# A change to a kernel

A Trainium2 kernel in raw Bass. Each change is traced through the code before it is run; then its result is given, and at the end why.

## The inputs

From the reference program:

~~~python
D_MODEL = 1024
BATCH = 1
SEQ = 256
DEPTH = 2
HEAD_DIM = 64
H_A = 8
KV_RANK = 128
H_IDX = 8
D_IDX = 64
TOPK_MAX = 256
H_B = 8
Q_BLOCK = 128
N_BUCKETS = 32
T5_MAX_DIST = 128
G_C = 8
CHUNK = 128
C_WIDTH = G_C * HEAD_DIM
G_D = 8
D_WIDTH = G_D * HEAD_DIM
CONV_W = 3
D_FF = 2816
N_EVEN = (DEPTH + 1) // 2
N_ODD = DEPTH // 2
ALPHA = (2.0 * DEPTH) ** 0.25
BETA = (8.0 * DEPTH) ** -0.25
LN_EPS = 1e-5
EVEN_WIDTHS = (H_A * HEAD_DIM, KV_RANK, H_IDX * D_IDX, D_IDX, H_IDX,
               H_B * HEAD_DIM, H_B * HEAD_DIM, H_B * HEAD_DIM, H_B)
ODD_WIDTHS = (C_WIDTH, C_WIDTH, D_WIDTH, D_WIDTH, D_WIDTH)
EVEN_PROJ = sum(EVEN_WIDTHS)
ODD_PROJ = sum(ODD_WIDTHS)
EVEN_MIX = H_A * HEAD_DIM + H_B * HEAD_DIM
ODD_MIX = C_WIDTH + D_WIDTH
F32 = jnp.float32
N_MIXERS = 4
GRID_W = 64
MEM_LEN = 256
NORM_EPS = 1e-6
ATT_HEADS = 16
ATT_KV_HEADS = 4
ATT_HEAD_DIM = D_MODEL // ATT_HEADS
ATT_Q_W = ATT_HEADS * ATT_HEAD_DIM
ATT_KV_W = ATT_KV_HEADS * ATT_HEAD_DIM
WINDOW = 128
def setup_inputs(seed=0):
    out = dict(first_inputs(seed))
    for name, value in second_inputs(seed + 1).items():
        if name != "x":
            out[name + "_2"] = value
    return out
def setup_inputs(seed=0):
    import zlib
    import numpy as np
    out = dict(_drawn_inputs(seed))
    spreads = {}
    factors = {'od_sgu_g': 25.086,
     'a_sink_2': 8.0,
     'b_lb_logits_2': 8.0,
     'ffn_conv_b_2': 3.322,
     'od_sgu_b': 2.695}
    for name, (base, spread) in spreads.items():
        noise = np.random.default_rng([zlib.crc32(name.encode()), seed]).standard_normal(out[name].shape)
        drawn = base * np.exp(spread * noise) if base else spread * noise
        out[name] = jnp.asarray(drawn.astype(out[name].dtype))
    for name, factor in factors.items():
        out[name] = (out[name] * factor).astype(out[name].dtype)
    return out
~~~

## The kernel

This version passes the check below. Parts that the changes do not touch are left out, as marked.

~~~python
from contextlib import ExitStack
import numpy as np
import concourse.bass as bass
from concourse import mybir
F32 = mybir.dt.float32
F32R = mybir.dt.float32r
BF16 = mybir.dt.bfloat16
I32 = mybir.dt.int32
ALU = mybir.AluOpType
ACT = mybir.ActivationFunctionType
AX = mybir.AxisListType
ALPHA = 4.0 ** 0.25
# ... lines 13 to 26 left out
        up, down = ("up1", "down1") if kind == 1 else ("up2", "down2")
# ... lines 28 to 69 left out
SCHED, FIRST, FILL = schedule()
NTILE = len(SCHED)
SPLIT = [m for m in range(NTILE) if SCHED[m][0][:3] != "mem"]
PLACE = {m: i for i, m in enumerate(SPLIT)}
DONE = [0] * NTILE
# ... lines 75 to 77 left out
    DONE[_m] = _n
for _m in range(NTILE - 2, -1, -1):
    if SCHED[_m][3] == 0:
        DONE[_m] = DONE[_m + 1]
# ... lines 82 to 85 left out
LAST = [FIRST["ev_o"] + 3, ffn_down(0, 10), FIRST["od_o"] + 3, ffn_down(1, 10),
# ... lines 87 to 94 left out
NEXT = [l + len(f) + 1 for l, f in zip(LAST, FILL)]
MS0 = {"even": 0, 0: 8, "odd": 30, 1: 38, "window": 60, 2: 72, "hgrn": 94, 3: 106}
CC = {}
# ... lines 98 to 103 left out
PC = {}
# ... lines 105 to 112 left out
        self.sem, self.n = sem, 0
    def up(self):
        self.n += 1
        return self.sem
# ... lines 117 to 130 left out
def program(nc, T, out):
    with ExitStack() as ctx:
        pe, ve, ac, po, sp = nc.tensor, nc.vector, nc.scalar, nc.gpsimd, nc.sync
# ... lines 134 to 142 left out
        XS = sb("XS", [128, 8, 512], F32R)
        MS = sb("MS", [128, 12, 512], F32R)
# ... lines 145 to 155 left out
        bank = [ctx.enter_context(nc.psum_tensor(f"ps{i}", [128, 512], F32)) for i in range(8)]
        accs = [[bank[0], bank[1]], [bank[2], bank[3]]]
# ... lines 158 to 161 left out
        MEM = ar[:, ARENA - 2048:ARENA].rearrange("p (k t) -> p k t", k=8)
        MK = [ar[:, a:a + 1024] for a in (8240, 10306)]
        MV = [ar[:, a + 1024:a + 2048] for a in (8240, 10306)]
        def C(name, rows=128):
            a, b = CC[name]
            return cc[0:rows, a:b]
# ... lines 168 to 180 left out
        w_hi, w_lo_p, w_lo_v, w_done = sem("w_hi"), sem("w_lo_p"), sem("w_lo_v"), sem("w_done")
        dv, aa, pp = mark("dv"), mark("aa"), mark("pp")
# ... lines 183 to 191 left out
        ms_hi, ms_lo = mark("ms_hi"), mark("ms_lo")
# ... lines 193 to 214 left out
        def high_part(m):
            if m in PLACE:
                p, w = PLACE[m], SCHED[m][2]
                if m == 0:
                    ac.wait_ge(d_w0, 16)
                    ac.activation(whi[0][:, 0:1024], raw[0][:, 0:1024], ACT.Copy).then_inc(w_hi0)
                    landed(ac, 0)
                    ac.activation(whi[0][:, 1024:2048], raw[0][:, 1024:2048], ACT.Copy).then_inc(w_hi)
                    return
                landed(ac, m)
                if p >= NSPLIT:
                    ac.wait_ge(w_done, DONE[SPLIT[p - NSPLIT]])
                ac.activation(parts_of(m)[0][:, 0:w], raw[m % NRAW][:, 0:w], ACT.Copy).then_inc(w_hi)
# ... lines 228 to 235 left out
        def low_part_dve(m):
            if m in PLACE and (not POOLT[m] or SHARED[m]):
                r, (hi, lo), w = raw[m % NRAW], parts_of(m), SCHED[m][2]
                if m == 0:
                    a, b = slice(0, 1024), slice(1024, 2048)
                    ve.wait_ge(w_hi0, 1)
                    ve.tensor_tensor(lo[:, a], r[:, a], hi[:, a].bitcast(F32), ALU.subtract).then_inc(w_lo0)
                    ve.wait_ge(w_hi, 1)
                    ve.tensor_tensor(lo[:, b], r[:, b], hi[:, b].bitcast(F32), ALU.subtract).then_inc(w_lo_v)
# ... lines 245 to 247 left out
                ve.tensor_tensor(lo[:, c], r[:, c], hi[:, c].bitcast(F32), ALU.subtract).then_inc(w_lo_v)
        ahead = {"act": 0, "pool": 0, "dve": 0, "sp": 0}
        def act_weights(m):
            while ahead["act"] <= min(m, NTILE - 1):
                high_part(ahead["act"])
                ahead["act"] += 1
# ... lines 254 to 257 left out
        def dve_weights(m):
            while ahead["dve"] <= min(m, NTILE - 1):
                low_part_dve(ahead["dve"])
                ahead["dve"] += 1
# ... lines 262 to 265 left out
        def weights(m):
            if POOLT[m]:
                pe.wait_ge(w_lo_p, LOP[m])
            if not POOLT[m] or SHARED[m]:
                pe.wait_ge(w_lo_v, LOV[m])
            return parts_of(m)
        def project(m, o, ready=None, blocks=(0, 1)):
            S = XS
            if m == 0:
                pe.wait_ge(w_lo0, 1)
                hi, lo = parts_of(0)
            else:
                hi, lo = weights(m)
            for i in blocks[:SCHED[m][2] // 1024]:
                d = o[:, 256 * i:256 * i + 256]
                if m == 0 and i == 1:
                    weights(0)
                for k in range(8):
                    if ready and i == 0:
                        ready(k)
                    c = slice(1024 * i + 128 * k, 1024 * i + 128 * k + 128)
                    pe.matmul(d, hi[:, c], S[:, k, 0:256], start=(k == 0), stop=False)
                    pe.matmul(d, hi[:, c], S[:, k, 256:512], start=False, stop=False)
                    last = pe.matmul(d, lo[:, c], S[:, k, 0:256], start=False, stop=(k == 7))
            if blocks[-1] == 1:
                last.then_inc(w_done)
        def accumulate(tiles, S, ks, n, accs, ready, first, last):
            per = 2048 // n
            c = min(n, 512)
            times = SCHED[tiles[-1]][3]
            got = [(i,) + parts_of(m) for i, m in enumerate(tiles)]
            seen = -1
            whole = list(range((n + 511) // 512))
            for tt in range(2):
                if times < 4:
                    parts = [(got, whole)]
                elif tt == 0:
                    parts = [(got[:-1], whole), (got[-1:], [0]), (got[-1:], [1])]
                else:
                    parts = [(got, [0]), (got, [1])]
                for some, hs in parts:
                    for i, hi, lo in some:
                        if i > seen:
                            weights(tiles[i])
                            seen = i
                        for j in range(per):
                            k = ks[i * per + j]
                            ready(k, tt)
                            sh = S[:, k, 128 * tt:128 * tt + 128]
                            sl = S[:, k, 256 + 128 * tt:384 + 128 * tt]
                            begin = first and i == 0 and j == 0
                            end = last and i == len(got) - 1 and j == per - 1
                            for p, (x, w) in enumerate(((sh, hi), (sh, lo), (sl, hi))):
                                for h in hs:
                                    ins = pe.matmul(accs[tt][h][:, 0:c], x, w[:, n * j + c * h:n * j + c * h + c],
                                                    start=(begin and p == 0), stop=(end and p == 2))
                    if times == 4 and len(hs) == 1:
                        ins.then_inc(w_done)
                if times == 2 or (times == 1 and tt == 1):
                    ins.then_inc(w_done)
        def output(m0, K, ready):
            n = K // 2
            for i in range(n - 2):
                accumulate([m0 + i], MS, [2 * i, 2 * i + 1], 1024, accs, ready, i == 0, False)
            accumulate([m0 + n - 2, m0 + n - 1], MS, list(range(K - 4, K)), 1024, accs, ready, False, True)
        def ms_ready(base, place=lambda k: k):
            return lambda k, tt: pe.wait_ge(ms_lo.sem, base + place(k) + 1)
        def xs_both(n):
            def ready(k):
                if k % 4 == 0:
                    pe.wait_ge(xs0.sem, 2 * n + k // 4 + 1)
                    pe.wait_ge(xs1.sem, 2 * n + k // 4 + 1)
            return ready
        def xs_half(n):
            return lambda k, tt: pe.wait_ge((xs1 if tt else xs0).sem, 2 * n + (2 if tt else k // 4 + 1))
        def no_wait(k, tt=0):
            return None
        def ms_high(chunk, src):
            ac.activation(MS[:, chunk, 0:256], src, ACT.Copy).then_inc(ms_hi.up())
        def ms_low(chunk, src):
            ve.wait_ge(ms_hi.sem, ms_lo.n + 1)
            ve.tensor_tensor(MS[:, chunk, 256:512], src, MS[:, chunk, 0:256].bitcast(F32),
                             ALU.subtract).then_inc(ms_lo.up())
        def root_dve(dst, src, scale, eps):
            ve.wait_ge(dv.sem, dv.n)
            ve.tensor_scalar(dst, src, scale, eps, ALU.mult, ALU.add).then_inc(nv.up())
# ... lines 352 to 356 left out
        def newton(dst, src, scale, eps, between=lambda: None):
            n = src.shape[1]
            a, b, y = nw[:, 0:n], nw[:, 16:16 + n], dst
            ve.tensor_scalar(a, src, scale, eps, ALU.mult, ALU.add).then_inc(dv.up())
# ... lines 361 to 386 left out
        def norm_pe(n):
# ... lines 388 to 390 left out
            for tt in range(2):
                for f, i, j in CUTS[n][tt]:
                    fill_pe(n, f, i, j)
                for q in range(2):
# ... lines 395 to 399 left out
                    for i in range(4):
                        k = 4 * q + i
                        last = pe.transpose(o[:, 128 * i:128 * i + 128], rows[:, tt, 128 * k:128 * k + 128], ident)
                    last.then_inc(tp.up())
# ... lines 404 to 407 left out
        def fill_pe(n, f, first, end):
# ... lines 409 to 415 left out
            for x in range(first, end):
                if name == "mem_k":
                    b, k = x // 8, x % 8
                    last = pe.matmul(key_bank(n)[:, 256 * b:256 * b + 256], w[:, 1024 * b + 128 * k:1024 * b + 128 * k + 128],
                                     MEM[:, k, :], start=(k == 0), stop=(k == 7))
                else:
                    tt, k = x // 4, x % 4
                    alone = n != 5
                    last = pe.matmul(bank[6 + tt][:, :], MEM[:, 4 * (i % 2) + k, 128 * tt:128 * tt + 128],
                                     w[:, 512 * k:512 * k + 512], start=(k == 0 and (alone or f == 0)),
                                     stop=(k == 3 and (alone or f == 1)))
            if end == (16 if name == "mem_k" else 8):
                last.then_inc(w_done)
        def fill_act(n):
            for f, m in enumerate(FILL[n]):
                name, i = SCHED[m][0], SCHED[m][1]
                if name == "mem_k":
                    ac.wait_ge(w_done, DONE[m])
                    ac.activation(MK[i // 2][:, 512 * (i % 2):512 * (i % 2) + 512], key_bank(n)[:, :], ACT.Copy).then_inc(f_out.up())
                elif i in (0, 3):
                    ac.wait_ge(w_done, DONE[m])
                    for tt in range(2):
                        ac.activation(MV[i // 2][:, 512 * tt:512 * tt + 512], bank[6 + tt][:, :], ACT.Copy).then_inc(f_out.up())
        def fill_dve(n):
            if n == 3:
                ve.wait_ge(w_done, DONE[FILL[n][0]])
# ... lines 442 to 452 left out
        def xs_act(n, tt):
            for q in range(2):
                hi, lo, bv = xs_views(tt, q)
                ac.wait_ge(tp.sem, 4 * n + 2 * tt + q + 1)
                ac.activation(hi, bv, ACT.Copy).then_inc(xh.up())
        def xs_dve(n, tt):
            for q in range(2):
                hi, lo, bv = xs_views(tt, q)
                ve.wait_ge(xh.sem, 4 * n + 2 * tt + q + 1)
                ve.tensor_tensor(lo, bv, hi.bitcast(F32), ALU.subtract).then_inc((xs1 if tt else xs0).up())
        def layer_norm_dve(n, tt):
            o = 32 * tt
            for h in range(2):
                c = half_rows(h)
                ve.wait_ge(w_done, acc_done(n, tt, h))
# ... lines 468 to 503 left out
        def residual_dve(n, tt):
            def gained(h):
                c = half_rows(h)
                ve.tensor_tensor(yb[:, tt, c], accs[tt][h][:, :], gb[:, 0, c], ALU.mult).then_inc(dv.up())
# ... lines 508 to 550 left out
        def norm_act(n):
# ... lines 552 to 555 left out
            if n == 0:
                ac.wait_ge(g_tp.sem, 1)
                ac.activation(gp[0:32, 0:128], bank[7][0:32, 0:128], ACT.Copy).then_inc(g_cp.up())
# ... lines 559 to 615 left out
        def mem_pe():
            pe.wait_ge(b_out.sem, 8)
            for q in range(4):
                for tt in range(2):
                    pe.wait_ge(m_rw.sem, tt + 1)
                    for i in range(2):
                        k = 2 * q + i
                        last = pe.transpose(bank[q][:, 256 * i + 128 * tt:256 * i + 128 * tt + 128],
                                            gb[:, tt, 128 * k:128 * k + 128], ident)
                last.then_inc(m_tp.up())
        def prelude_pe():
            pe.wait_ge(d_id, 16)
            for tt in range(2):
                pe.wait_ge(d_x[tt], 16)
                for q in range(2):
                    o = bank[x_bank[tt][q]]
                    for i in range(4):
                        k = 4 * q + i
                        last = pe.transpose(o[:, 128 * i:128 * i + 128], xn[:, tt, 128 * k:128 * k + 128], ident)
                    last.then_inc(x_tp.up())
# ... lines 636 to 638 left out
        def prelude_act():
            for tt in range(2):
                for q in range(2):
                    hi, lo, bv = x_views(tt, q)
                    ac.wait_ge(x_tp.sem, 2 * tt + q + 1)
                    ac.activation(hi, bv, ACT.Copy).then_inc(x_hi.up())
            act_weights(1)
        def mem_act():
            ac.wait_ge(d_pc, 16)
            for k in range(8):
                ac.wait_ge(m_tp.sem, k // 2 + 1)
                ac.activation(MEM[:, k, :], bank[k // 2][:, 256 * (k % 2):256 * (k % 2) + 256], ACT.Copy,
                              scale=col("memg", k)).then_inc(m_ev.up())
# ... lines 652 to 655 left out
        def prelude_dve():
            ve.memset(mhalf, -0.5).then_inc(half.up())
            for tt in range(2):
                for q in range(2):
                    hi, lo, bv = x_views(tt, q)
                    ve.wait_ge(x_hi.sem, 2 * tt + q + 1)
                    ve.tensor_tensor(lo, bv, hi.bitcast(F32), ALU.subtract).then_inc(x_lo.up())
# ... lines 663 to 687 left out
        def top_pe(h, base, s, score):
            if h >= 2:
                pe.wait_ge(a_ex.sem, base + h - 1)
            score(s[h % 2]).then_inc(a_sc.up())
        def turn_pe(h, base, t, P, pairs):
            pe.wait_ge(a_nm.sem, base + h + 1)
            if h >= 2:
                pe.wait_ge(a_pt[h % 2].sem, (base + h) // 2)
            p = P[h % len(P)]
            for a, b in pairs:
                last = pe.transpose(t[h % 2][:, b:b + 128], p[:, a:a + 128], ident)
            last.then_inc(a_tn.up())
        def turned_pe(h, base):
            pe.wait_ge(a_pt[h % 2].sem, (base + h) // 2 + 1)
        def top_dve(h, base, s, NM, segs, sink=None):
            nm = NM[h % 4]
            ve.wait_ge(a_sc.sem, base + h + 1)
# ... lines 705 to 715 left out
        def soft_act(h, base, s, P, NM, segs, sink=None):
            nm, p = NM[h % 4], P[h % len(P)]
            ac.wait_ge(a_mx.sem, base + h + 1)
            if h >= len(P):
                ac.wait_ge(a_tn.sem, base + h - len(P) + 1)
# ... lines 721 to 725 left out
        def normal_dve(h, base, P, NM, segs, sink=None):
            nm, p = NM[h % 4], P[h % len(P)]
            ve.wait_ge(a_ex.sem, base + h + 1)
# ... lines 729 to 736 left out
        def copy_act(h, base, t, PT, n):
            if h % 2 == 0:
                ac.wait_ge(a_tn.sem, base + h + 1)
                if h >= 2:
                    ac.wait_ge(a_va.sem, base + h - 1)
                ac.activation(PT[0][:, 0:n], t[0][:, 0:n], ACT.Copy).then_inc(a_pt[0].up())
        def copy_dve(h, base, t, PT, n):
            if h % 2:
                ve.wait_ge(a_tn.sem, base + h + 1)
                if h >= 2:
                    ve.wait_ge(a_va.sem, base + h - 1)
                ve.tensor_copy(PT[1][:, 0:n], t[1][:, 0:n]).then_inc(a_pt[1].up())
        R = Arena(ar)
# ... lines 750 to 757 left out
        S = R(384)
# ... lines 759 to 761 left out
        MB = R(192).bitcast(BF16)
# ... lines 763 to 781 left out
        def even_pe():
# ... lines 783 to 816 left out
            accumulate([ev_], XS, [0, 1, 2, 3], 512, acc, no_wait, True, False)
            accumulate([ev_ + 1], XS, [4, 5, 6, 7], 512, acc, no_wait, False, True)
# ... lines 819 to 853 left out
        def score_b(o, h):
            c = 256 * h
            pe.wait_ge(e_ac.sem, max(AT_QB[h // 2], AT_KB[h // 2]))
            for tt in range(2):
                a, b = esegs[tt]
                pe.matmul(o[:, a:b], QX[:, c + 128 * tt:c + 128 * tt + 128], KX[:, c:c + b - a], start=True, stop=False)
                last = pe.matmul(o[:, b - 128:b], identb, cmb, start=False, stop=True)
            return last
        def pair_free(p):
            if p == 0:
                pe.wait_ge(e_ac.sem, 16)
            if p >= 2:
                pe.wait_ge(ms_lo.sem, E0 + p - 1)
# ... lines 867 to 885 left out
        def score_a(o, h):
# ... lines 887 to 891 left out
            for tt in range(2):
# ... lines 893 to 895 left out
                last = pe.matmul(o[:, a:b], identb, MB[:, a:b], start=False, stop=True)
# ... lines 897 to 914 left out
        def even_act():
            def out_of(m, i, dst, scale=1.0):
                ac.wait_ge(w_done, DONE[m])
                b = bank[4 + [0, 1, 2, 0, 1, 2, 3, 0, 0, 0, 3, 3][m - ea]]
                ac.activation(dst, b[:, 256 * i:256 * i + 256], ACT.Copy, scale=scale).then_inc(e_ac.up())
            def heads_of(m, i, dst, c, scale=1.0):
                ac.wait_ge(w_done, DONE[m])
                b = bank[4 + [0, 1, 2, 0, 1, 2, 3, 0, 0, 0, 3, 3][m - ea]]
                for r in range(2):
                    p = slice(64 * r, 64 * r + 64)
                    ins = ac.activation(dst[p, 512 * c + 256 * r:512 * c + 256 * r + 256], b[p, 256 * i:256 * i + 256], ACT.Copy,
                                        scale=scale)
# ... lines 927 to 933 left out
            for j in range(2):
# ... lines 935 to 937 left out
                ac.wait_ge(w_done, DONE[ea + 1 + j])
                ac.activation(QI[:, 512 * j:512 * j + 512], bank[5 + j][:, :], ACT.Copy, scale=0.125).then_inc(e_ac.up())
# ... lines 940 to 951 left out
            ac.activation(FW[z, :], FW[z, :], ACT.Exp, scale=-1.0).then_inc(aa.up())
# ... lines 953 to 962 left out
            for tt in range(2):
                ac.wait_ge(w_done, DONE[ev_ + 1] - 1 + tt)
                ac.activation(VB[:, 512 * tt:512 * tt + 512], bank[tt][:, :], ACT.Copy).then_inc(e_ac.up())
# ... lines 966 to 968 left out
            for i in range(-2, 22):
# ... lines 970 to 981 left out
                if i == 1:
                    ac.wait_ge(w_done, DONE[eb + 1])
                    ac.activation(QA[:, 256:768], bank[7][:, :], ACT.Copy).then_inc(e_ac.up())
# ... lines 985 to 988 left out
                if 0 <= i - 6 < 8:
# ... lines 990 to 993 left out
                    ac.activation(QL[h % 3], bank[7][:, 0:256], ACT.Copy, scale=0.125).then_inc(e_ql.up())
# ... lines 995 to 998 left out
        def even_dve():
# ... lines 1000 to 1018 left out
            ve.tensor_tensor(S[:, 0:128], S[:, 0:128], C("cmf"), ALU.add).then_inc(dv.up())
            ve.tensor_tensor(S[:, 256:384], S[:, 256:384], C("cmf"), ALU.add).then_inc(dv.up())
# ... lines 1021 to 1039 left out
            ve.tensor_tensor_scan(FW[z, :], C("ones", 104), FZ[z, :], 0.0, ALU.mult, ALU.add).then_inc(dv.up())
# ... lines 1041 to 1097 left out
        R = Arena(ar)
# ... lines 1099 to 1122 left out
        def ffn_act(k):
            act_weights(ffn_up(k, 1) + 1)
            for j in range(22):
# ... lines 1126 to 1128 left out
                ac.wait_ge(w_done, DONE[t])
# ... lines 1130 to 1135 left out
                else:
                    ac.activation(g[:, 0:256], o[:, 0:256], ACT.Identity, scale=w[1],
# ... lines 1138 to 1145 left out
            act_weights(NEXT[2 * k + 1])
        def ffn_dve(k):
            dve_weights(ffn_up(k, 1) + 1)
            for j in range(22):
# ... lines 1150 to 1173 left out
                dve_weights(t + 3)
                ms_low(j % 6, h)
                if j % 2 and 0 < j // 2 < 9:
                    dve_weights(t + 4)
            dve_weights(NEXT[2 * k + 1] - (k == 1))
        def ffn_pool(k):
            pool_weights(NEXT[2 * k + 1])
        def ffn_sp(k):
# ... lines 1182 to 1185 left out
            sp_weights(NEXT[2 * k + 1])
        R = Arena(ar)
        VG, XC = R(1024), R(1024)
        GN, SW = R(512), R(1024)
        MSR = MS[:, :, :].rearrange("p c t -> p (c t)")
        XH, XL, WH, WL = MSR[:, 4096:5120], MSR[:, 5120:6144], MSR[:, 2048:3072], MSR[:, 3072:4096]
# ... lines 1192 to 1202 left out
        M0 = MS0["odd"]
        def odd_pe():
            accumulate([ov], XS, [0, 1, 2, 3], 512, [[bank[0]], [bank[1]]], xs_half(1), True, False)
            accumulate([ov + 1], XS, [4, 5, 6, 7], 512, [[bank[0]], [bank[1]]], xs_half(1), False, True)
            project(ot, bank[4])
            project(ot + 1, bank[5])
            filled(1)
            project(ot + 2, bank[6])
            project(ot + 3, bank[7])
            pe.wait_ge(o_u.sem, 1)
            project(ot + 4, bank[4])
            pe.wait_ge(o_u.sem, 2)
            project(ot + 5, bank[5])
            pe.wait_ge(o_wl.sem, 2)
            pe.wait_ge(d_sb, 16)
            for c in range(4):
                o = bank[[6, 7, 4, 5][c]]
                pe.wait_ge(o_z.sem, c + 1)
                pe.matmul(o[:, :].rearrange("p (t n) -> p t n", t=2), C("ones", 1)[:, 0:128],
                          SB[:, 256 * c:256 * c + 256].unsqueeze(1).to_broadcast([1, 2, 256]), start=True, stop=False)
                w = slice(256 * c, 256 * c + 256)
                for tt in range(2):
# ... lines 1225 to 1228 left out
                    last = pe.matmul(d, XH[:, x], WL[:, w], start=False, stop=(tt == 1))
                last.then_inc(o_mx.up())
            for j in range(2):
                pe.wait_ge(o_x.sem, j + 1)
                project(ot + 6 + j, bank[6 + j])
            output(oo, 8, ms_ready(M0))
        def odd_act():
            act_weights(ov + 3)
            for tt in range(2):
                ac.wait_ge(w_done, DONE[ov + 1] - 1 + tt)
                ac.activation(VG[:, 512 * tt:512 * tt + 512], bank[tt][:, :], ACT.Gelu_apprx_tanh).then_inc(o_vg.up())
            for j in range(2):
                act_weights(ot + j + 2)
                ac.wait_ge(w_done, DONE[ot + j])
# ... lines 1243 to 1246 left out
            ac.activation(WH, SW, ACT.Copy).then_inc(o_wh.up())
            for i in range(4):
                act_weights(ot + i + 4)
                if i == 1:
                    ac.wait_ge(o_vn.sem, 1)
                    ac.activation(XH, XC, ACT.Copy).then_inc(o_xh.up())
                ac.wait_ge(w_done, DONE[ot + 2 + i])
                if i >= 2:
                    ac.wait_ge(o_z.sem, i - 1)
                ac.activation(GC[i % 2], bank[[6, 7, 4, 5][i]][:, 0:256], ACT.Copy).then_inc(o_gc.up())
# ... lines 1257 to 1266 left out
            act_weights(NEXT[2])
        def odd_dve():
            ve.wait_ge(d_sw, 16)
            ve.tensor_tensor(SW.rearrange("p (g t) -> p g t", g=8), SW.rearrange("p (g t) -> p g t", g=8),
                             C("tril").unsqueeze(1).to_broadcast([128, 8, 128]), ALU.mult).then_inc(o_sw.up())
# ... lines 1272 to 1274 left out
            dve_weights(ot)
# ... lines 1276 to 1278 left out
            ve.tensor_reduce(S1, v3, AX.X, ALU.add).then_inc(dv.up())
# ... lines 1280 to 1283 left out
            dve_weights(ot + 3)
            ve.wait_ge(o_sx.sem, 1)
            ve.tensor_reduce(S2, x3, AX.X, ALU.add).then_inc(dv.up())
# ... lines 1287 to 1293 left out
            dve_weights(ot + 4)
            ve.wait_ge(o_wh.sem, 1)
            ve.tensor_tensor(WL, SW, WH.bitcast(F32), ALU.subtract).then_inc(o_wl.up())
            for i in range(4):
                if i < 3:
                    dve_weights(ot + 5 + i)
# ... lines 1300 to 1312 left out
            dve_weights(oo)
# ... lines 1314 to 1324 left out
            for j in range(2):
                ve.wait_ge(w_done, DONE[ot + 6 + j])
# ... lines 1327 to 1331 left out
            dve_weights(NEXT[2])
        def odd_pool():
            pool_weights(NEXT[2])
        def odd_sp():
            sp.wait_ge(ms_lo.sem, MS0["odd"])
# ... lines 1337 to 1339 left out
            sp.wait_ge(xr.sem, xr_at(1, 1, 1))
            sp.dma_start(SB, bass.AP(tensor=T["od_sgu_b"].tensor, offset=0, ap=[[0, 1], [1, 1024]])).then_inc(d_sb, 16)
            sp_weights(oo + 1)
            gains_sp(2)
        class Cross:
            def __init__(self, m0, layer, base, ms1, pbank, vbank, s, t, P, PT, NM):
                a = (10818, 12354)[layer]
                self.MK, self.MV, self.XQ = MK[layer], MV[layer], ar[:, a:a + 1024]
                self.m0, self.layer, self.base, self.ms1 = m0, layer, base, ms1
                self.pbank, self.vbank, self.s, self.t = pbank, vbank, s, t
                self.P, self.PT, self.NM = P, PT, NM
                self.xq, self.va = mark(f"c_xq{layer}"), mark(f"c_va{layer}")
        csegs = [(0, 256), (256, 512)]
        cpairs = [(0, 0), (128, 256), (256, 128), (384, 384)]
        def cross_score(X, o, h):
            pe.wait_ge(X.xq.sem, h // 2 + 1)
            for tt in range(2):
                c = 256 * h + 128 * tt
                last = pe.matmul(o[:, 256 * tt:256 * tt + 256], X.XQ[:, c:c + 128], X.MK[:, 256 * h:256 * h + 256],
# ... lines 1359 to 1366 stand in the diff
            last.then_inc(a_va.up())
        def cross_query_act(X, j):
            ac.wait_ge(w_done, DONE[X.m0 + j])
            ac.activation(X.XQ[:, 512 * j:512 * j + 512], X.pbank[j][:, :], ACT.Copy,
                          scale=float(np.float32(128 ** -0.5))).then_inc(X.xq.up())
        R = Arena(ar)
        KR, QR, VN = R(512), R(2048), R(512)
        wQ = [R(512) for _ in range(2)]
        wT = [R(512) for _ in range(2)]
        wP = [R(512) for _ in range(4)]
# ... lines 1377 to 1385 stand in the diff
        r_qh, r_qs = mark("r_qh"), mark("r_qs")
        r_ns, r_in, r_rot, r_out, r_vn = mark("r_ns"), mark("r_in"), mark("r_rot"), mark("r_out"), mark("r_vn")
        WB, W0 = 16, MS0["window"]
# ... lines 1389 to 1412 stand in the diff
                    turned_pe(i - 4, WB)
                    window_values(i - 5)
                if 16 <= i - 4 < 20:
                    turned_pe(i - 4, WB)
# ... lines 1417 to 1437 stand in the diff
            for tt in range(2):
                t = slice(128 * tt, 128 * tt + 128)
                pe.matmul(o[:, 256 * tt:256 * tt + 256], QS[:, c, r, t], KD[:, c // 4, r, :], start=(tt == 0), stop=False)
                pe.matmul(o[:, 256 * tt:256 * tt + 256], QS[:, c, r, t], KL[:, c // 4, r, :], start=False, stop=False)
            for tt in range(2):
                d = o[:, 128:256] if tt == 0 else o[:, 256:384]
                last = pe.matmul(d, identb, cmb if tt == 0 else cmb2, start=False, stop=(tt == 1))
            return last
# ... lines 1446 to 1455 stand in the diff
                    last = pe.matmul(o[64 * r:64 * r + 64, 0:256], VN[:, 256 * s + 64 * kvh:256 * s + 64 * kvh + 64],
                                     wPT[r][:, 256 * s:256 * s + 256], start=(s == 0), stop=(s == 1))
                    if s == 1:
                        last.then_inc(a_va.up())
        def sink_of(i):
            if i >= 16:
                return None
            h = whead(i)[2]
            return col("sink", h), NS[:, h:h + 1]
        def rope_in_act(i):
# ... lines 1466 to 1479 stand in the diff
        def head_rows(r):
            return slice(64 * r, 64 * r + 64)
        def split_act(i):
            ac.wait_ge(r_out.sem, i + 1)
            for r in range(2):
                if i == 0:
                    src = KR[head_rows(r), :].rearrange("p (j t) -> p j t", j=2)
                    ac.activation(KD[head_rows(1 - r), :, r, :], src, ACT.Copy)
                    ins = ac.activation(KD[head_rows(r), :, r, :], src, ACT.Copy)
                else:
                    src = QR[head_rows(r), 512 * i - 512:512 * i].rearrange("p (c t) -> p c t", c=2)
                    ins = ac.activation(QS[head_rows(r), 2 * i - 2:2 * i, r, :], src, ACT.Copy)
            ins.then_inc(r_qh.up())
        def split_dve(i):
            ve.wait_ge(r_qh.sem, i + 1)
            for r in range(2):
                if i == 0:
                    src = KR[head_rows(r), :].rearrange("p (j t) -> p j t", j=2)
                    ve.memset(KL[head_rows(1 - r), :, r, :].bitcast(F32), 0.0)
                    ins = ve.tensor_tensor(KL[head_rows(r), :, r, :], src, KD[head_rows(r), :, r, :].bitcast(F32), ALU.subtract)
                else:
                    src = QR[head_rows(r), 512 * i - 512:512 * i].rearrange("p (c t) -> p c t", c=2)
                    ins = ve.tensor_tensor(QS[head_rows(1 - r), 2 * i - 2:2 * i, r, :], src,
                                           QS[head_rows(r), 2 * i - 2:2 * i, r, :].bitcast(F32), ALU.subtract)
            ins.then_inc(r_qs.up())
# ... lines 1505 to 1510 stand in the diff
            act_weights(wp)
            rope_in_act(1)
            ac.wait_ge(r_ns.sem, 1)
# ... lines 1514 to 1546 stand in the diff
        def window_dve():
            a, b = PC["sink"]
            ve.tensor_scalar(NS, pc[:, a:b], -1.0, None, ALU.mult).then_inc(r_ns.up())
            dve_weights(wv)
            rope_dve(0)
            dve_weights(wp)
            split_dve(0)
            rope_dve(1)
            dve_weights(wp + 1)
            split_dve(1)
            dve_weights(wp + 2)
            for i in range(-2, 26):
                if 0 <= i < 20:
                    top_dve(i, WB, wS, wNM, csegs, sink_of(i))
                if 0 <= i - 2 < 20:
                    normal_dve(i - 2, WB, wP, wNM, csegs, sink_of(i - 2))
                if 0 <= i - 3 < 20:
                    copy_dve(i - 3, WB, wTB, wPT, 512)
                if 0 <= i - 4 < 16 and i % 2:
                    p = (i - 4) // 2
                    ms_low(p, wV[p % 2][:, 0:256])
# ... lines 1568 to 1579 stand in the diff
        def window_sp():
            sp_weights(wo + 3)
            gains_sp(4)
            next_gain_sp(4)
        R = Arena(ar)
        HV = yb
        SZ, SQ = R(512), R(512)
        SN = [R(512) for _ in range(2)]
        LF = R(514)
        QQ = [R(256) for _ in range(2)]
        GT = [R(256) for _ in range(2)]
        FL, FE = R(512), R(512)
        X1_, X2_, X3_ = R(256), R(512), R(512)
        HS = [R(512) for _ in range(2)]
        UD = R(64)
        SR, RS = R(256), R(256)
        UG = [R(256) for _ in range(2)]
        ON = [R(256) for _ in range(2)]
        AA, EG, MM = R(48), R(48), R(16)
# ... lines 1599 to 1606 left out
        MAIN, DIAG, HVAL, HSUM = bank[4], bank[5], bank[6], bank[7]
        hv, hx, hw, ht, ho = (FIRST["hg_" + k] for k in "vxwto")
        HB, H0 = 36, MS0["hgrn"]
        xS, xT = [bank[6], bank[7]], [bank[4], bank[5]]
        X1 = Cross(hx, 1, 36, H0, xT, xT, xS, xT, hP, hPT, hNM)
# ... lines 1612 to 1622 left out
        def hgrn_pe():
            accumulate([hv], XS, [0, 1], 1024, accs, xs_half(6 - 1), True, False)
            filled(5)
            project(hx, bank[4], xs_both(6 - 1))
            project(hx + 1, bank[5])
            accumulate([hw], XS, [2, 3], 1024, accs, no_wait, False, False)
            for i in range(2):
                top_pe(i, HB, xS, lambda o, i=i: cross_score(X1, o, i))
            accumulate([hw + 1], XS, [4, 5], 1024, accs, no_wait, False, False)
            pe.wait_ge(X1.xq.sem, 2)
# ... lines 1633 to 1636 left out
            accumulate([hw + 2], XS, [6, 7], 1024, accs, no_wait, False, True)
            for i in range(2):
                turned_pe(i, HB)
                cross_value(X1, i, i)
            for n in range(10):
                if n < 8:
# ... lines 1643 to 1646 left out
                    project(at_z(n), BZ[n % 2])
                elif n == 8:
                    accumulate([ho], MS, [8, 9], 1024, accs, rows_free, True, False)
                else:
                    accumulate([ho + 2], MS, [0, 1], 1024, accs, head_done, False, False)
                if n == 0:
                    for i in range(2, 4):
                        pe.wait_ge(ms_lo.sem, H0 + i - 1)
# ... lines 1655 to 1657 left out
                if n < 8:
# ... lines 1659 to 1662 left out
                    project(at_q(n), BQ[n % 2])
                elif n == 8:
                    accumulate([ho + 1], MS, [10, 11], 1024, accs, head_done, False, False)
                else:
                    accumulate([ho + 3], MS, [2, 3], 1024, accs, head_done, False, False)
                if n == 0:
                    for i in range(2, 4):
                        turned_pe(i, HB)
# ... lines 1671 to 1675 left out
            accumulate([ho + 4, ho + 5], MS, [4, 5, 6, 7], 1024, accs, head_done, False, True)
        def head_done(k, tt):
            pe.wait_ge(ms_lo.sem, H0 + (k - 8 if k >= 8 else k + 4) + 1)
# ... lines 1679 to 1681 left out
        def scores_pe(h):
# ... lines 1683 to 1685 left out
            else:
                pe.wait_ge(ms_lo.sem, H0 + 4)
# ... lines 1688 to 1700 left out
            for half_, X in ((64, X2_), (128, X3_)):
                for o in range(0, 256, 2 * half_):
                    L_, R_ = slice(o, o + half_), slice(o + half_, o + 2 * half_)
                    for x, ks, qs in ((X[:, 0:256], L_, R_), (X[:, 256:512], R_, L_)):
                        tile, r = ks.start // 128, ks.start % 128
                        last = pe.matmul(MAIN[r:r + half_, 256 * tile + qs.start:256 * tile + qs.stop], x[:, ks], x[:, qs],
                                         start=True, stop=True)
            last.then_inc(h_sc.up())
        def values_pe(h):
# ... lines 1710 to 1713 left out
            for sb_ in range(2):
                last = pe.matmul(HVAL[:, 0:256], HV[:, sb_, 128 * h:128 * h + 128], HS[h % 2][:, 256 * sb_:256 * sb_ + 256],
                                 start=(sb_ == 0), stop=(sb_ == 1))
            last.then_inc(h_va.up())
        def squares_pe(h):
# ... lines 1719 to 1721 left out
            pe.matmul(HSUM[:, 0:256], C("ones")[:, 0:128], SR, start=True, stop=True).then_inc(h_su.up())
        def hgrn_act():
# ... lines 1724 to 1727 left out
            cross_query_act(X1, 0)
            act_weights(hw + 1)
            cross_query_act(X1, 1)
# ... lines 1731 to 1738 left out
            for tt in range(2):
                for h in range(2):
                    ac.wait_ge(w_done, DONE[hw + 2] - 1 + tt)
                    ac.activation(HV[:, tt, 512 * h:512 * h + 512], accs[tt][h][:, :], ACT.Copy).then_inc(h_vn.up())
# ... lines 1743 to 1745 left out
            for n in range(11):
                if 0 <= n - 1 < 8:
# ... lines 1748 to 1752 left out
                    for d in range(2):
                        o = 8 * d + h
                        ins = ac.activation(lf[:, d, 1:257], SZ[:, 256 * d:256 * d + 256], ACT.Ln, bias=lm[:, o:o + 1],
                                            scale=e0[:, o:o + 1])
# ... lines 1757 to 1759 left out
                if 0 <= n - 1 < 8:
# ... lines 1761 to 1764 left out
                    ac.activation(NN, DD, ACT.Exp, scale=-1.0).then_inc(h_de.up())
# ... lines 1766 to 1768 left out
                if n < 8:
                    ac.wait_ge(w_done, DONE[at_z(n)])
# ... lines 1771 to 1775 left out
                    ac.activation(SN[n % 2], BZ[n % 2][:, :], ACT.Sigmoid, scale=-1.0).then_inc(h_sz.up())
# ... lines 1777 to 1788 left out
                if n < 8:
                    ac.wait_ge(w_done, DONE[at_q(n)])
# ... lines 1791 to 1796 left out
            act_weights(NEXT[6])
        def root_act(h):
# ... lines 1799 to 1801 left out
            ac.activation(RS, HSUM[:, 0:256], ACT.Ln, bias=EPS, scale=1.0 / 128).then_inc(aa.up())
            ac.wait_ge(aa.sem, aa.n)
            ac.activation(RS, RS, ACT.Exp, scale=-0.5).then_inc(h_rs.up())
# ... lines 1805 to 1885 left out
        def differences_dve(h):
# ... lines 1887 to 1890 left out
            ve.tensor_reduce(steps[:, :, 1:8], lf[:, :, 17:241].rearrange("p d (j n) -> p d j n", n=32), AX.X, ALU.add).then_inc(dv.up())
# ... lines 1892 to 1907 left out
        def masked_dve(h):
# ... lines 1909 to 1912 left out
            ve.tensor_tensor(s, MAIN[:, :], C("m1"), ALU.mult).then_inc(dv.up())
            ve.tensor_tensor(UD, DIAG[:, 0:64], C("mbc"), ALU.mult).then_inc(h_mk.up())
# ... lines 1915 to 1945 left out
        def hgrn_pool():
            pool_weights(at_q(1))
            for n in range(1, 8):
                if n < 3:
                    po.wait_ge(h_fa.sem, n)
                else:
                    po.wait_ge(ms_lo.sem, H0 + 4 + n - 2)
# ... lines 1953 to 2049 left out
def constants():
# ... lines 2051 to 2053 left out
    def put(name, a):
        lo, hi = CC[name]
# ... lines 2056 to 2064 left out
    for tile in range(2):
        for s in range(128):
            b = s // 32
            lo = 128 * tile + 32 * b
# ... lines 2069 to 2075 left out
    put("sin", np.tile(np.sin(ang), (4, 1)))
    rot = np.zeros((128, 128))
# ... lines 2078 to 2091 left out
def layouts(d):
# ... lines 2093 to 2101 left out
    def span(lo, n=1):
# ... lines 2103 to 2111 left out
    wx = np.concatenate([w, fw], axis=1)
# ... lines 2113 to 2155 left out
    def put(name, v):
        lo, hi = PC[name]
# ... lines 2158 to 2187 left out
~~~

## The check

Each version is built for the chip and then run in the instruction-level simulator with its race detector on. The run must end, and the outputs must be finite and agree with the reference within bounds. A version can fail by a data race, a semaphore race, a deadlock, NaN or inf, wrong values, a read of memory that it has not written, or a refusal by the build. The simulator fills memory that was never written with NaN and refuses most reads of bytes that still belong to an earlier tile.

## Change 1, to the kernel above

~~~diff
--- before.py
+++ after.py
@@ -1359,8 +1359,8 @@
                                  start=True, stop=True)
             return last
         def cross_value(X, h, at):
-            if h >= 2:
-                pe.wait_ge(ms_lo.sem, X.ms1 + h - 1)
+            if h >= 2 * X.layer:
+                pe.wait_ge(ms_lo.sem, X.ms1 + h - X.layer)
             for s in range(2):
                 last = pe.matmul(X.vbank[h % 2][:, 0:256], X.MV[:, 512 * s + 128 * h:512 * s + 128 * h + 128],
                                  X.PT[at % 2][:, 256 * s:256 * s + 256], start=(s == 0), stop=(s == 1))
@@ -1377,9 +1377,10 @@
         wPT = [R(512) for _ in range(2)]
         wNM = [R(8) for _ in range(4)]
         NS = R(16)
-        wS, wTB, wV = [bank[0], bank[1]], [bank[2], bank[3]], [bank[4], bank[5]]
+        wS, wTB, wV = [bank[4], bank[5]], [bank[6], bank[6]], [bank[7][:, 0:256], bank[7][:, 256:512]]
+        wIN = [bank[1], bank[0], bank[1], bank[0], bank[1]]
         wk, wv, wq, wp, wx, wo = (FIRST["wa_" + k] for k in "kvqpxo")
-        X0 = Cross(wx, 0, 16 + 16, MS0["window"] + 8, [bank[6], bank[7]], wV, wS, wTB, wP, wPT, wNM)
+        X0 = Cross(wx, 0, 16 + 16, MS0["window"] + 8, [bank[0], bank[3]], wV, wS, wTB, wP, wPT, wNM)
         QS = MS[:, 0:8, :].rearrange("p c (r t) -> p c r t", r=2)
         KD = MS[:, 8:10, :].rearrange("p c (r t) -> p c r t", r=2)
         KL = MS[:, 10:12, :].rearrange("p c (r t) -> p c r t", r=2)
@@ -1389,24 +1390,27 @@
         def whead(i):
             c, r = i // 2, i % 2
             return c, r, (c % 4) + 4 * r + 8 * (c // 4)
-        def rotate_pe(i, o):
+        def rotate_pe(i):
             pe.wait_ge(r_in.sem, i + 1)
-            pe.matmul(o[:, :], C("rot"), wQ[i % 2], start=True, stop=True).then_inc(r_rot.up())
+            if i:
+                pe.wait_ge(r_out.sem, i)
+            pe.matmul(bank[2][:, :], C("rot"), wQ[i % 2], start=True, stop=True).then_inc(r_rot.up())
         def window_pe():
-            project(wk, bank[4], xs_both(3))
+            project(wk, wIN[0], xs_both(3))
             filled(3)
-            project(wq, bank[6])
-            rotate_pe(0, bank[7])
-            accumulate([wv], XS, list(range(8)), 256, [[bank[0]], [bank[1]]], no_wait, True, True)
-            pe.wait_ge(r_out.sem, 1)
-            rotate_pe(1, bank[7])
-            project(wp, bank[5])
+            project(wq, wIN[1])
+            rotate_pe(0)
+            accumulate([wv], XS, list(range(8)), 256, [[bank[3][:, 0:256]], [bank[3][:, 256:512]]], no_wait, True, True)
+            rotate_pe(1)
+            project(wp, wIN[2])
             for i in range(-2, 26):
                 if 0 <= i < 20:
                     if i == 0:
                         pe.wait_ge(r_vn.sem, 2)
                     top_pe(i, WB, wS, lambda o, i=i: window_score(o, i) if i < 16 else cross_score(X0, o, i - 16))
                 if 0 <= i - 3 < 20:
+                    if i > 3:
+                        turned_pe(i - 4, WB)
                     turn_pe(i - 3, WB, wTB, wP, cpairs)
                 if 0 <= i - 4 < 16 and i % 2:
                     turned_pe(i - 5, WB)
@@ -1417,21 +1421,37 @@
                     cross_value(X0, i - 20, i - 4)
                 if i in (0, 1):
                     pe.wait_ge(r_in.sem, 2)
-                    project(wp + 1, bank[6], blocks=(i,))
-                if i in (5, 6):
+                    project(wp + 1, wIN[3], blocks=(i,))
+                if i in (2, 3):
+                    pe.wait_ge(r_in.sem, 3)
+                    project(wp + 2, wIN[4], blocks=(i - 2,))
+                if i in (4, 5):
                     pe.wait_ge(r_in.sem, 4)
-                    project(wp + 2, bank[6], blocks=(i - 5,))
-                if i in (8, 9):
-                    pe.wait_ge(r_in.sem, 5)
-                    project(wx, bank[6], blocks=(i - 8,))
-                if i in (11, 12):
-                    pe.wait_ge(r_out.sem, 5)
-                    project(wx + 1, bank[7], blocks=(i - 11,))
-                if i in (1, 3, 7):
-                    j = {1: 2, 3: 3, 7: 4}[i]
-                    pe.wait_ge(r_out.sem, j)
-                    rotate_pe(j, bank[7])
-            output(wo, 12, ms_ready(W0))
+                    project(wx, bank[0], blocks=(i - 4,))
+                if i in (6, 7):
+                    project(wx + 1, bank[3], blocks=(i - 6,))
+                if i in (0, 4, 7):
+                    rotate_pe({0: 2, 4: 3, 7: 4}[i])
+                if i in wOUT:
+                    k = wOUT.index(i)
+                    if k == 0:
+                        pe.wait_ge(X0.xq.sem, 2)
+                        pe.wait_ge(r_out.sem, 5)
+                    output_block(wo + k // 2, k % 2, k, W0)
+            accumulate([wo + 4, wo + 5], MS, [8, 9, 10, 11], 1024, accs, ms_ready(W0), False, True)
+        wOUT = [9, 10, 12, 13, 15, 17, 19, 21]
+        def output_block(m, j, k, base):
+            hi, lo = weights(m)
+            pe.wait_ge(ms_lo.sem, base + k + 1)
+            for tt in range(2):
+                sh = MS[:, k, 128 * tt:128 * tt + 128]
+                sl = MS[:, k, 256 + 128 * tt:384 + 128 * tt]
+                for p, (x, w) in enumerate(((sh, hi), (sh, lo), (sl, hi))):
+                    for h in range(2):
+                        last = pe.matmul(accs[tt][h][:, 0:512], x, w[:, 1024 * j + 512 * h:1024 * j + 512 * h + 512],
+                                         start=(k == 0 and p == 0), stop=False)
+            if j == 1:
+                last.then_inc(w_done)
         def window_score(o, i):
             c, r, h = whead(i)
             pe.wait_ge(r_qs.sem, 2 + c // 2)
@@ -1446,10 +1466,8 @@
         def window_values(i):
             c = i // 2
             o = wV[c % 2]
-            if c >= 2:
-                pe.wait_ge(ms_lo.sem, W0 + c - 1)
-            elif c == 1:
-                pe.wait_ge(r_in.sem, 3)
+            if c >= 1:
+                pe.wait_ge(ms_lo.sem, W0 + c)
             for s in range(2):
                 for r in range(2):
                     kvh = 2 * (c // 4) + r
@@ -1466,14 +1484,14 @@
             ac.wait_ge(w_done, DONE[[wk, wq, wp, wp + 1, wp + 2][i]])
             if i >= 2:
                 ac.wait_ge(r_out.sem, i - 1)
-            ac.activation(wQ[i % 2], bank[[4, 6, 5, 6, 6][i]][:, :], ACT.Copy, scale=0.125 if i else 1.0).then_inc(r_in.up())
+            ac.activation(wQ[i % 2], wIN[i][:, :], ACT.Copy, scale=0.125 if i else 1.0).then_inc(r_in.up())
         def rope_dve(i):
             v2 = lambda ap: ap.rearrange("p (a n) -> p a n", a=2)
             bc = lambda name: C(name).unsqueeze(1).to_broadcast([128, 2, 256])
             dst = KR if i == 0 else QR[:, 512 * i - 512:512 * i]
             q, x = wQ[i % 2], wT[i % 2]
             ve.wait_ge(r_rot.sem, i + 1)
-            ve.tensor_tensor(v2(x), v2(bank[7][:, :]), bc("sin"), ALU.mult).then_inc(dv.up())
+            ve.tensor_tensor(v2(x), v2(bank[2][:, :]), bc("sin"), ALU.mult).then_inc(dv.up())
             ve.tensor_tensor(v2(dst), v2(q), bc("cos"), ALU.mult).then_inc(dv.up())
             ve.wait_ge(dv.sem, dv.n)
             ve.tensor_tensor(dst, dst, x, ALU.add).then_inc(r_out.up())
@@ -1505,6 +1523,7 @@
         def pair_act(p, ms0, V, ready):
             ac.wait_ge(a_va.sem, ready)
             ms_high(p, V[p % 2][:, 0:256])
+        wHIGH = {0: wx, 3: wx + 1, 5: wo, 7: wo + 1, 10: wo + 2, 11: wo + 3, 14: wo + 4, 18: wo + 5, 22: NEXT[4]}
         def window_act():
             act_weights(wv)
             rope_in_act(0)
@@ -1514,33 +1533,26 @@
             split_act(0)
             act_weights(wp + 1)
             for tt in range(2):
-                ac.wait_ge(w_done, DONE[wv] - 1 + tt)
-                ac.activation(VN[:, 256 * tt:256 * tt + 256], bank[tt][:, 0:256], ACT.Copy).then_inc(r_vn.up())
+                ac.wait_ge(w_done, DONE[wv])
+                ac.activation(VN[:, 256 * tt:256 * tt + 256], bank[3][:, 256 * tt:256 * tt + 256], ACT.Copy).then_inc(r_vn.up())
             split_act(1)
             act_weights(wp + 2)
             rope_in_act(2)
             for i in range(-2, 26):
-                if i in (3, 5, 9):
-                    split_act({3: 2, 5: 3, 9: 4}[i])
+                if i in (2, 6, 9):
+                    split_act({2: 2, 6: 3, 9: 4}[i])
                 if 0 <= i - 3 < 20:
                     copy_act(i - 3, WB, wTB, wPT, 512)
                 if 0 <= i - 4 < 16 and i % 2:
                     pair_act((i - 4) // 2, W0, wV, WB + i - 3)
                 if 16 <= i - 4 < 20:
                     pair_act(8 + i - 20, W0, wV, WB + i - 3)
-                if i == 0:
-                    act_weights(wx)
-                if i == 2:
-                    rope_in_act(3)
-                if i == 5:
-                    act_weights(wx + 1)
-                if i == 7:
-                    rope_in_act(4)
-                    act_weights(wo)
-                if i in (10, 13):
-                    j = (i - 10) // 3
-                    cross_query_act(X0, j)
-                    act_weights(wo + 1 + j)
+                if i in (2, 4):
+                    rope_in_act(2 + i // 2)
+                if i in (6, 8):
+                    cross_query_act(X0, i // 2 - 3)
+                if i in wHIGH:
+                    act_weights(wHIGH[i])
                 if 0 <= i < 20:
                     soft_act(i, WB, wS, wP, wNM, csegs, sink_of(i))
             act_weights(NEXT[4])
@@ -1568,12 +1580,12 @@
                 if 16 <= i - 4 < 20:
                     p = 8 + i - 20
                     ms_low(p, wV[p % 2][:, 0:256])
-                if i in (0, 5):
-                    dve_weights(wx + (i == 5))
-                if i in (1, 3, 7):
-                    rope_dve({1: 2, 3: 3, 7: 4}[i])
-                if i in (3, 5, 9):
-                    split_dve({3: 2, 5: 3, 9: 4}[i])
+                if i in (1, 3):
+                    dve_weights(wx + i // 2)
+                if i in (0, 4, 7):
+                    rope_dve({0: 2, 4: 3, 7: 4}[i])
+                if i in (2, 6, 9):
+                    split_dve({2: 2, 6: 3, 9: 4}[i])
             dve_weights(NEXT[4])
         def window_pool():
             pool_weights(NEXT[4])
~~~

### Trace

1. Hunks in diff order.
 - `cross_value`: wait becomes `ms1 + h - layer` for `h >= 2 * layer`.
 - Banks: scores in 4/5, transposes both in 6, values in the two halves of 7, projections in 1,0,1,0,1, rotation in 2, cross queries in 0 and 3.
 - `rotate_pe`: gains a wait on `r_out`.
 - `window_pe`: `wv` goes to bank 3 halves. Projections move to trips 0-7, `turned_pe` precedes `turn_pe`, and eight `output_block`s run inside the loop at `wOUT`.
 - `window_values`: waits for `W0 + c` from c = 1.
 - ACT: `wHIGH`, the VN copy, and the split, rope and query trips. DVE: the trips of weights, rope and split.

2. `cross_value`. Layer 1 keeps `h >= 2` and `ms1 + h - 1`. Layer 0 has ms1 = 60 + 8 = 68. h = 0 waits for 68, the low part of pair 7; h = 3 waits for 71, pair 10. `ms_low` follows `ms_high` on the same source, so both readers of bank 7 are finished before PE writes either half.

3. `window_values` at c = 1 waits for 61, pair 0 done. At c = 7 it waits for 67, pair 6 done. Within a pair the order is s0 r0, s0 r1, s1 r0, s1 r1. The start flags touch quadrants 0-1 and then 2-3. The Trainium skill's PSUM page says a start clears bits, not data, over the bank and written quadrants, so the finished other half keeps its values.

4. Does bank 6 lose a transpose when both parities share it? `turn_pe(h)` runs at trip h+3, after `turned_pe(h-1)`. For h = 1 this is `a_pt[0] >= 9`, incremented by `copy_act(0)`. For h = 2 it is `a_pt[1] >= 9`, from `copy_dve(1)`. For h = 19 it is `a_pt[0] >= 18`, the copy of h = 18. PE therefore writes bank 6 only after the previous reader.

5. Can that wait close a cycle with `a_va`? `copy(h)` needs `a_va >= 16 + h - 1`, head h-2's value. For even h this is issued by PE trip h+3, and the next turn that waits on `copy(h)` is at trip h+4. For odd h, head h-2 belongs to the pair issued at trip h+2. Both values precede the waiting turn.

6. `wv` in bank 3. n = 256 and per = 8; the tt loop is outermost, so half 0 ends before half 1 starts. The old wait `DONE[wv] - 1 + tt` shows two increments. ACT now waits for `DONE[wv]` before reading either half, so no PE write meets the read. `wx + 1` enters bank 3 at trip 6, behind `r_vn >= 2` at trip 0.

7. Projection banks. `wk` is in bank 1; `wp` reuses it after `rotate_pe(0)` waited `r_in >= 1`. `wq` is in bank 0; `wp + 1` waits `r_in >= 2`. `wp + 2` in bank 1 waits for 3, and `wx` in bank 0 waits for 4. Bank 2 rotation i waits `r_out >= i`, whose final add stands behind a `dv` wait covering the bank read. Output starts with `xq >= 2` and `r_out >= 5`, which frees 0, 1, 2 and 3.

8. Entry from the previous norm. Banks 0-3 held the accumulators that its normalisation reads; `xs_both(3)` waits for products of those rows before `wk` writes bank 1. The other new users follow. `filled(3)` precedes all except `wk`. The exact fill and view banks are in left-out lines.

9. Rope schedule.
 - Rotation 2: ACT input before the loop, PE 0, DVE 0, `split_act(2)` at ACT 2, `split_dve(2)` at DVE 2.
 - Rotation 3: ACT 2 needs `DONE[wp+1]` from PE 1, PE 4, DVE 4, split 6.
 - Rotation 4: ACT 4 needs `DONE[wp+2]` from PE 3, PE 7, DVE 7, split 9.
 - Scores of head 4 need `r_qs` 3 (trip 2), head 8 needs 4 (trip 6), head 12 needs 5 (trip 9). Each arrives earlier.

10. Output blocks. Trips 9,10,12,13,15,17,19,21 serve k = 0..7. Low parts of pairs 0..7 arise at trips 5,7,9,11,13,15,17,19, always earlier. k = 0, p = 0 starts each of the four banks once; the last accumulation passes `first` False and ends with stop. Weight column 1024j + 512h and chunk k match `output`. One `w_done` per tile fits if these tiles have one increment; their SCHED entry is left out. The old call on a single tile gives two only if times is 2.

11. Are whi slots freed before ACT needs them? NSPLIT is left out, but the old trips are consistent with three slots. With three, `wx+1` at ACT 3 needs PE 1, `wo` at 5 needs PE 3, `wo+1` at 7 needs PE 5, `wo+2` at 10 needs PE 7, `wo+3` at 11 needs `wo` at PE 10, `wo+4` at 14 needs PE 13, `wo+5` at 18 needs PE 17, and the tile `NEXT[4]` at 22 needs `wo+3` at PE 21. Mem tiles are outside PLACE. Every trip is later than its producer, even the tightest.

12. Do the low parts of `wo`..`wo+3` exist in time? `weights(wo)` at PE 9 waits for Pool, or for DVE if `POOLT` is false or `SHARED` is true. DVE calls only `dve_weights(wx)` and `wx+1` at trips 1 and 3, then `NEXT[4]` after the loop. A DVE share in any of the four would stop PE with DVE waiting on later turns. `POOLT` and `SHARED` are left out. `window_pool` has no loop waits of its own printed and runs through `NEXT[4]`, so a Pool-made tile arrives. The printed lines leave this open and show no DVE share.

13. `high_part(wo+4)` at ACT 14 needs the DMA after `sp_weights(wo + 3)`, `gains_sp(4)` and `next_gain_sp(4)`. Their waits are left out. If they concerned only the previous norm, which is over, SP would move on; nothing printed ties them to trips after 14.

14. XQ of layer 0 at `ar[10818:11842]` is written at ACT 6 and 8. The window arena sums to 512+2048+512+1024+1024+2048+1024+32+16 = 8240 columns, ending at MK[0] if it starts at zero, and MK[0]/MV[0] end at 10288. XQ lies past both, and moving its write earlier meets no window tile.

15. MS: `ms_high(p)` overwrites QS chunk p after `a_va` of both heads, hence after their scores. Chunks 8-11 replace KD and KL only after head 15. Output only reads chunks already finished. At exit `ms_ready` reaches 72, so bank 7 is drained before the next norm.

16. Weighing: no race or wrong value appears in the bank moves, and each trip order runs forward. The riskiest new access is the shared bank 6, closed by `turned_pe(i - 4, WB)`. The remaining danger is a hang from unseen DVE shares of `wo` tiles or an SP wait. The forecast is a pass.

Verdict before the run: it passes the check (chance of passing: 70 in 100).

### Result

The version passed the check. It also gave the right result on a Trainium2 chip.

## Why change 1 passed

A near version failed with a data race:

~~~text
PsumBankConflict: PSUM bank conflict (core 0): Activation READ(ps3) and the earlier PE WRITE(ps3) both use PSUM bank 3, partitions 0-31, and nothing orders them: the earlier instruction is PE instruction #4301 and engine Activation is only synchronized with PE instructions through #4282.
Prior Instruction I-4825 :  PE Matmult out=[dt.float32@ps3_set+256:[[512, 128], [1, 256]]] in=[dt.float32r@whi2_set+1536:[[2048, 128], [1, 256]], dt.float32r@XS_set+3200:[[4096, 128], [1, 128]]] start_tensor_calc=False stop_tensor_calc=False tile_size=(128, 128) tile_position=(0, 0) 
[cut]
~~~

From that version to this one:

~~~diff
--- before.py
+++ after.py
@@ -1360,6 +1360,6 @@
             return last
         def cross_value(X, h, at):
-            if h >= 2:
-                pe.wait_ge(ms_lo.sem, X.ms1 + h - 1)
+            if h >= 2 * X.layer:
+                pe.wait_ge(ms_lo.sem, X.ms1 + h - X.layer)
             for s in range(2):
                 last = pe.matmul(X.vbank[h % 2][:, 0:256], X.MV[:, 512 * s + 128 * h:512 * s + 128 * h + 128],
@@ -1467,6 +1467,6 @@
             c = i // 2
             o = wV[c % 2]
-            if c >= 2:
-                pe.wait_ge(ms_lo.sem, W0 + c - 1)
+            if c >= 1:
+                pe.wait_ge(ms_lo.sem, W0 + c)
             for s in range(2):
                 for r in range(2):
@@ -1534,5 +1534,5 @@
             act_weights(wp + 1)
             for tt in range(2):
-                ac.wait_ge(w_done, DONE[wv] - 1 + tt)
+                ac.wait_ge(w_done, DONE[wv])
                 ac.activation(VN[:, 256 * tt:256 * tt + 256], bank[3][:, 256 * tt:256 * tt + 256], ACT.Copy).then_inc(r_vn.up())
             split_act(1)
~~~

The easiest place to break was bank sharing between engines. The change puts both token halves of the `wv` product into bank 3 and both value buffers `wV` into bank 7. Disjoint columns do not help: the Trainium skill's PSUM page says any two engines on one bank and quadrant collide, whichever bytes they touch.

For bank 3 the deciding line is `ac.wait_ge(w_done, DONE[wv])`. With `DONE[wv] - 1 + tt`, ACT's first copy, tt = 0, needs only the first `w_done` increment, while PE still writes columns 256 to 511. The near version's message shows this pair: an Activation read of ps3 against PE instruction #4301, a matmul into `ps3_set+256`, with ACT synchronized only through #4282.

For bank 7 the waits `W0 + c` and `X.ms1 + h - X.layer` make PE wait for `ms_low` of the preceding pair or head before writing the other half. `ms_low` itself waits for `ms_high`, so both readers are finished. The near version waited for one low part less, and its lines have no wait at all for c = 1 in `window_values` or for h below 2 in `cross_value`. For `cross_value` that likely gives the same conflict on bank 7; the message stops at bank 3, so it is not shown by a run. In the kernel before the change the two `wv` halves and the two `wV` buffers had separate banks.

The trace in hindsight. The forecast was right. Steps 2, 3 and 6 name the three waits that differ from the near version, and step 6 describes the bank 3 conflict exactly. Steps 4 and 5 close the shared transpose bank 6. In step 14, "MK[0]/MV[0] end at 10288" is correct, since 8240 + 2048 = 10288, but "XQ lies past both" leaves out MK[1]/MV[1], 10306 to 12354, which overlap XQ at 10818 to 11842; when they are filled rests on left-out lines, so the step does not show that an earlier write to XQ is safe. Step 11 guessed three slots for NSPLIT; steps 8, 12 and 13 rested on left-out lines. The pass settles the doubts about a hang in 12 and 13 and about entry banks in 8.

To carry over. When results that had separate PSUM banks are packed into halves of one bank, check that every wait between the PE writer and the ACT or DVE readers covers the whole bank, including the half the reader does not touch.
